# A change to a kernel

A Trainium2 kernel in raw Bass. Each change is traced through the code before it is run; then its result is given, and at the end why.

## The inputs

From the reference program:

~~~python
D_MODEL = 1024
BATCH = 1
SEQ = 128
DEPTH = 1
DEC_BATCH = 1
DEC_SEQ = 128
PAST_LEN = 128
GRID_W = 64
D_S5 = 768
S5_H = 16
N_S5_GROUPS = D_S5 // S5_H
S5_STATE = 64
D_FNET = D_MODEL - D_S5
N_FNET_GROUPS = 4
FNET_GW = D_FNET // N_FNET_GROUPS
N_EXPERTS = 32
TOP_K = 4
D_FF = D_MODEL
SWIGLU_LIMIT = 7.0
SWIGLU_ALPHA = 1.702
RMS_EPS = 1e-6
DT_MIN = 1e-3
DT_MAX = 1e-1
POS_TEMP = 10000.0
kernel_name = 'hymba_s5_fnet_moe_diffusion_step'
_drawn_inputs = setup_inputs
def setup_inputs(seed: int = 0) -> dict:
    key = jax.random.key(seed)
    ks = jax.random.split(key, 32)
    f32 = jnp.float32
    def nrm(k, shape, scale):
        return scale * jax.random.normal(k, shape, f32)
    G, P, H, E, D = N_S5_GROUPS, S5_STATE, S5_H, N_EXPERTS, D_MODEL
    lam_im = jnp.broadcast_to(jnp.pi * jnp.arange(P, dtype=f32), (DEPTH, 2, G, P)) + nrm(ks[7], (DEPTH, 2, G, P), 0.01)
    return {
        'x_prompt': nrm(ks[0], (BATCH, SEQ, D), 1.0),
        'x_sample': nrm(ks[1], (DEC_BATCH, DEC_SEQ, D), 1.0),
        'c': nrm(ks[2], (DEC_BATCH, D), 1.0),
        'state_s5_re': nrm(ks[3], (DEC_BATCH, DEPTH, 2, G, P), 0.3),
        'state_s5_im': nrm(ks[4], (DEC_BATCH, DEPTH, 2, G, P), 0.3),
        'c_ctx': nrm(ks[5], (D,), 1.0),
        'w_ada': nrm(ks[6], (DEPTH, D, 6 * D), D ** -0.5),
        'b_ada': nrm(ks[8], (DEPTH, 6 * D), 0.01),
        'norm1_g': 1.0 + nrm(ks[9], (DEPTH, D), 0.02),
        'w_in': nrm(ks[10], (DEPTH, D, D), D ** -0.5),
        's5_lam_re': -0.5 + nrm(ks[11], (DEPTH, 2, G, P), 0.01),
        's5_lam_im': lam_im,
        's5_log_dt': jax.random.uniform(ks[12], (DEPTH, 2, G), f32, math.log(DT_MIN), math.log(DT_MAX)),
        's5_b_re': nrm(ks[13], (DEPTH, 2, G, P, H), (2 * H) ** -0.5),
        's5_b_im': nrm(ks[14], (DEPTH, 2, G, P, H), (2 * H) ** -0.5),
        's5_c_re': nrm(ks[15], (DEPTH, 2, G, H, P), (2 * P) ** -0.5),
        's5_c_im': nrm(ks[16], (DEPTH, 2, G, H, P), (2 * P) ** -0.5),
        's5_d': nrm(ks[17], (DEPTH, D_S5), 1.0),
        's5_w_glu': nrm(ks[18], (DEPTH, D_S5, D_S5), D_S5 ** -0.5),
        'w_fnet': nrm(ks[19], (DEPTH, N_FNET_GROUPS, FNET_GW, FNET_GW), FNET_GW ** -0.5),
        'w_out': nrm(ks[20], (DEPTH, D, D), D ** -0.5),
        'norm2_g': 1.0 + nrm(ks[21], (DEPTH, D), 0.02),
        'w_router': nrm(ks[22], (DEPTH, D, E), D ** -0.5),
        'b_router': nrm(ks[23], (DEPTH, E), 0.01),
        'w_gate': nrm(ks[24], (DEPTH, E, D, D_FF), D ** -0.5),
        'b_gate': nrm(ks[25], (DEPTH, E, D_FF), 0.01),
        'w_up': nrm(ks[26], (DEPTH, E, D, D_FF), D ** -0.5),
        'b_up': nrm(ks[27], (DEPTH, E, D_FF), 0.01),
        'w_down': nrm(ks[28], (DEPTH, E, D_FF, D), D_FF ** -0.5),
        'b_down': nrm(ks[29], (DEPTH, E, D), 0.01),
        'norm_f_g': 1.0 + nrm(ks[30], (D,), 0.02),
    }
def setup_inputs(seed=0):
    import zlib
    import numpy as np
    out = dict(_drawn_inputs(seed))
    spreads = {}
    factors = {'s5_lam_re': 3.835,
     'b_router': 3.139,
     'b_gate': 8.0,
     'b_up': 8.0,
     'b_down': 8.0,
     'norm_f_g': 2.764}
    for name, (base, spread) in spreads.items():
        noise = np.random.default_rng([zlib.crc32(name.encode()), seed]).standard_normal(out[name].shape)
        drawn = base * np.exp(spread * noise) if base else spread * noise
        out[name] = __import__('jax').numpy.asarray(drawn.astype(out[name].dtype))
    for name, factor in factors.items():
        out[name] = (out[name] * factor).astype(out[name].dtype)
    return out
~~~

## The kernel

This version passes the check below. Parts that the changes do not touch are left out, as marked.

~~~python
import math
from contextlib import ExitStack
import numpy as np
import concourse.bass as bass
from concourse import mybir
F32 = mybir.dt.float32
BF16 = mybir.dt.bfloat16
I32 = mybir.dt.int32
ALU = mybir.AluOpType
ACT = mybir.ActivationFunctionType
AX = mybir.AxisListType
P = 128
D = 1024
L = 128
KD = D // P
CH = 4
NC = L // CH
G = 48
NP = G // 2
HS = 16
ST = 64
DS5 = G * HS
NCT = DS5 // P
TC = 2 * NC
NE = 32
SL_ = 32
NR = NE + 4 * 2 * L // SL_
NRT = NR + 1
HALF = 512
QU = D // 4
MODW = 256
EPS = 1e-6
TWO_PI = 2.0 * math.pi
# ... lines 34 to 36 left out
ROUND_MAGIC = 1.5 * 2.0 ** 23
NSLOT = 12
UNITS_E = 6
SCRATCH = 1024
_C = {}
# ... lines 42 to 46 left out
CW = _w
def constant_tile(w_fnet):
    t = np.zeros((P, CW), np.float32)
    def put(name, a):
        t[:a.shape[0], _C[name][0]:_C[name][0] + a.shape[1]] = a
# ... lines 52 to 69 left out
    put("iota", np.tile(np.arange(256.0), (P, 1)))
    put("eye", np.tile(np.eye(NE), (4, 1)))
# ... lines 72 to 77 left out
def position_table():
    t = np.arange(L)
    q = D // 4
    omega = (np.float32(1.0) / np.float32(10000.0) ** (np.arange(q, dtype=np.float32) / np.float32(q))).astype(np.float32)
    def emb(p):
        a = p.astype(np.float32)[:, None] * omega[None]
        return np.concatenate([np.sin(a), np.cos(a)], -1)
    lat = np.concatenate([emb(t // 64), emb(t % 64)], -1).astype(np.float32)
    return token_rows(np.zeros((L, D), np.float32), lat)
def token_rows(ctx, lat):
    a = np.stack([ctx, lat]).reshape(2, NC, 2, 2, D)
    return a.transpose(3, 0, 1, 2, 4).reshape(P, 2 * D)
def channel_rows(w):
    return w.reshape(3, 8, 2, HS, -1).transpose(0, 2, 1, 3, 4).reshape(DS5, -1)
def by_partition(w, tiles):
    return w.reshape(tiles, P, -1).transpose(1, 0, 2).reshape(P, -1)
def laid_out(x):
# ... lines 95 to 112 left out
    return [("constants", constant_tile(x['w_fnet'])), ("positions", position_table()),
# ... lines 114 to 117 left out
            ("biases", np.tile(biases, (3, 1))), ("w_router", by_partition(x['w_router'][0], KD)),
            ("b_router", x['b_router']), ("w_gate", x['w_gate']), ("w_up", x['w_up']), ("w_down", x['w_down']),
            ("norm_f_g", x['norm_f_g'])]
def build(nc, cst_d, pos_d, x_d, params_d, b_d, c_d, rows_d, skip_d, w_ada, w_in5, w_inf, w_glu, w_out, biases, w_router,
          b_router, w_gate, w_up, w_down, norm_f_g, y_prompt, y_sample, new_re, new_im):
    ctx = ExitStack()
    with ctx:
        BASE = 128 + SCRATCH
        SLOT = 4 * D * 4
        RING = BASE
        A_OFF = RING + 3 * SLOT
        B_OFF = A_OFF + 25344
        C_OFF = B_OFF + 24576
        W_OFF = C_OFF + 24576
        D_OFF = W_OFF + 18432
        U_OFF = D_OFF + 30720
        X_OFF = RING + 11 * SLOT
        HT_OFF = X_OFF + 8192
        F_OFF = RING + NSLOT * SLOT
        def at(name, off, shape, dt=F32):
            n = int(np.prod(shape[1:])) * (2 if dt == BF16 else 4)
            assert off + n <= 229344, name
            return nc.alloc_sbuf_tensor_at(name, shape, dt, offset=off)
        ring = [at(f"ring{i}", RING + i * SLOT, [P, 4, D]) for i in range(NSLOT)]
        HOME = ((9, 10, 6, 5, 4, 3), (7, 8, 1, 2, 0, 11))
        spare = at("spare", D_OFF, [P, 4, D])
        gm = at("gm", A_OFF, [P, 2, G, CH, HS])
        SL = at("SL", A_OFF, [P, NC + 1, 2, 2 * G])
# ... lines 146 to 149 left out
        KK = at("KK", B_OFF, [P, 5, NP, HS])
# ... lines 151 to 153 left out
        T = at("T", B_OFF + 13824, [P, CH, NP, HS])
        Zg = at("Zg", B_OFF + 13824, [P, 3, CH, 8 * HS])
        zT = at("zT", A_OFF, [P, NCT, 256])
        GT = at("GT", C_OFF, [P, 2, NP, P])
        SC = at("SC", C_OFF, [P, 2, 2, NP, 2 * NC])
# ... lines 159 to 166 left out
        U = at("U", U_OFF, [P, NP, TC])
# ... lines 168 to 174 left out
        PT = at("PT", F_OFF, [P, 256])
# ... lines 176 to 183 left out
        CO = F_OFF + 8192 + 6144
        cst = at("cst", CO, [P, CW])
        CB = CO + _C["triu"][0] * 4
# ... lines 187 to 189 left out
        XT = at("XT", CB + 2048, [P, 2, P])
# ... lines 191 to 193 left out
        MD = CO + CW * 4
# ... lines 195 to 206 left out
        GA = MD + 6 * MODW * 4
# ... lines 208 to 227 left out
        END = RING + HOME[0][0] * SLOT
# ... lines 229 to 233 left out
        def C(name, rows=slice(None)):
            a, b = _C[name]
            return cst[rows, a:b]
        ps = ctx.enter_context(nc.psum_tensor("ps", [P, 8, HALF], F32))
        kd_dram = nc.dram_tensor("k_windows", [2, HS, 7 * NP * HS], F32, kind="Internal").ap()
        x_dram = nc.dram_tensor("x_between", [P, 2 * D], F32, kind="Internal").ap()
        mods_dram = nc.dram_tensor("mod_rows_kept", [2, 4, D], F32, kind="Internal").ap()
        S = {}
        def sem(name):
            if name not in S:
                S[name] = ctx.enter_context(nc.semaphore(name))
            return S[name]
        NB = 5
        STAGES = (("m12", 1), ("hT", 4), ("gt0", (6, 0)), ("m1T", (7,)), ("u0", (0, 1)), ("gt0b", (2, 3, 4, 5)), ("gt1", 6),
# ... lines 248 to 251 left out
        for n_, k_ in STAGES:
            first[n_] = len(bank_of)
            for i_ in range(k_ if isinstance(k_, int) else len(k_)):
                b_ = len(bank_of) % NB if isinstance(k_, int) else k_[i_]
                bank_of.append(b_)
                turn_of.append(uses[b_])
                uses[b_] += 1
        bank_full = sem("bank_full")
        bank_drained = [sem(f"bank_drained{b}") for b in range(8)]
        def bank(stage, i=0):
            return ps[:, bank_of[first[stage] + i], :]
        def claim(pe, stage, i=0):
            n = first[stage] + i
            if turn_of[n]:
                pe.wait_ge(bank_drained[bank_of[n]], turn_of[n])
            return bank(stage, i)
        def filled(eng, stage, i=0):
            eng.wait_ge(bank_full, first[stage] + i + 1)
            return bank(stage, i)
        def drained(ins, stage, i=0):
            ins.then_inc(bank_drained[bank_of[first[stage] + i]], 1)
        def emptied(eng, stage, i=0):
            n = first[stage] + i
            eng.wait_ge(bank_drained[bank_of[n]], turn_of[n] + 1)
        OUT = [[ps[:, dq, tau * QU:(tau + 1) * QU] for dq in range(4)] for tau in range(2)]
        pG, pU, pX, pY = (ps[:, b, 0:QU] for b in (4, 5, 6, 7))
        pA, pS, pT = (ps[:, b, QU:2 * QU] for b in (4, 5, 6))
        SPARE = 3
        EARLY = (((1, 0), 0), ((1, 1), 1), ((0, 0), 2), ((0, 1), SPARE), ((2, 0), 2), ((2, 1), 2), ((3, 0), 2), ((3, 1), 0),
# ... lines 281 to 287 left out
        def early_tile(unit):
            h = early_home[unit]
            return spare if h == SPARE else ring[h]
        def early_wait(eng, unit):
            eng.wait_ge(early_in[early_home[unit]], 16 * (early_turn[unit] + 1))
            return early_tile(unit)
        def mod_bank(j):
            b, col = ((5, 0), (7, 0), (6, 0), (6, 1), (7, 0), (5, 0))[j]
            return ps[:, b, col * MODW:(col + 1) * MODW]
        block = ctx.enter_context(nc.Block())
        def tok_rows(j, s):
            b = (j % 2) * 64 + s * 32
            return slice(b, b + 32), j // 2
        def store_tokens(eng, j):
            for s, t in ((0, y_prompt), (1, y_sample)):
                rows, tau = tok_rows(j, s)
                eng.dma_start(t[0].rearrange("(c j) d -> j c d", j=CH)[j], yo[rows, tau, :]).then_inc(sem("y_out"), 16)
        W6 = [(w_gate, 0), (w_gate, 1), (w_up, 0), (w_up, 1), (w_down, 0), (w_down, 1)]
        UNITS = ("g0", "g1", "u0", "u1", "d0", "d1")
        unit_in = [[sem(f"{turn}_expert_{u}_in") for u in UNITS] for turn in ("even", "odd")]
        unit_used = [sem(f"expert_{u}_used") for u in UNITS]
        def slot(turn, i):
            r = ring[HOME[turn][i]][:, :, :]
            if i < 4:
                return r.rearrange("p k c -> p (k c)")
            return r.rearrange("p (q k) c -> p q (k c)", q=2)
        def half_of(w, i):
            if i < 4:
                return w.rearrange("(b p k) c -> b p (k c)", b=2, p=P)[i % 2]
            return w.rearrange("(b q p k) c -> b p q (k c)", b=2, q=2, p=P)[i % 2]
        @block.sync
        def _(sp):
            def load(dst, src, s):
                sp.dma_start(dst, src).then_inc(sem(s), 16)
            def early(unit):
                h, turn = early_home[unit], early_turn[unit]
                if turn:
                    sp.wait_ge(early_used[h], turn)
                sp.dma_start(early_tile(unit)[:, :, :].rearrange("p k c -> p (k c)"), w_ada[unit[0], unit[1]])\
                    .then_inc(early_in[h], 16)
# ... lines 328 to 368 left out
            def prefetch(e, i):
                sp.dma_start(slot(e, i), half_of(W6[i][0][0, e], i)).then_inc(unit_in[e][i], 16)
            sp.wait_ge(sem("mod_sums"), 4)
# ... lines 372 to 403 left out
            def rounds_before(e):
                return sp.value_load(tbl[0:1, bass.ds(e + 2 * NRT, 1)], min_val=1, max_val=NR)
# ... lines 406 to 430 left out
        def loc_out(copy, b, i):
            kb, r, g2 = i // 4, i // 2 % 2, i % 2
            at0 = g2 * G + 16 * kb
            return copy(SL[:, 1:NC + 1, r, at0:at0 + 16], b.rearrange("p (c x) -> p c x", x=16))
        def uc_out(copy, b, tau, n, jj):
            return copy(uc[:, 24 * n:24 * n + 24, 2 * tau + jj, :],
                        b[64 * jj:64 * jj + 64, 0:384].rearrange("p (g h) -> p g h", h=HS))
        def zt_out(copy, b, kb):
            return copy(zT[:, 2 * kb:2 * kb + 2, :].rearrange("p g (j x) -> p j g x", j=CH),
                        b.rearrange("p (j g x) -> p j g x", j=CH, g=2))
        def one_stream(a, s):
            return a.rearrange("p (a s c) -> p a s c", s=2, c=NC)[:, :, s, :]
        def state_rows(copy, t, d):
            rows = slice(64 * d, 64 * d + 64)
            chunks = slice(NC - 1 - t, NC - 5 - t if t < NC - 4 else None, -1) if d else slice(t, t + 4)
            return copy(SC[rows, :, :, :, :].rearrange("p r g k (s c) -> p (r g k s) c", c=NC)[:, :, chunks],
                        SL[rows, t:t + 4, :, :].rearrange("p t r x -> p (r x) t"))
# ... lines 448 to 459 left out
            pool.wait_ge(sem("mod_sums"), 3)
# ... lines 461 to 473 left out
        def _(pe):
            ident = C("ident")
            def tr(out, src):
                k = src.shape[0]
                return pe.transpose(out, src, ident[0:k, 0:k])
            def full(ins):
                ins.then_inc(bank_full, 1)
            def mod_half(j, b_):
                out = mod_bank(j)
                w = early_wait(pe, (j, b_))
                for k in range(4):
                    kk = 4 * b_ + k
                    for q in range(4):
                        ins = pe.matmul(out[32 * q:32 * q + 32, :], cs[:, 2 * kk:2 * kk + 32],
                                        w[:, k, q * MODW:(q + 1) * MODW], start=(kk == 0), stop=(kk == 7 and j < 2),
                                        skip_group_check=True)
                ins.then_inc(early_used[early_home[j, b_]], 1)
                if b_ == 0:
                    return
                if j < 2:
                    pe.wait_ge(early_used[early_home[j, b_]], early_turn[j, b_] + 1)
                    pe.sem_inc(sem("mod_filled"), 1)
                    return
                for q in range(4):
                    ins = pe.matmul(out[32 * q:32 * q + 32, :], ident[:, 32 * q:32 * q + 32], mod[:, j * MODW:(j + 1) * MODW],
                                    start=False, stop=True, skip_group_check=True)
                ins.then_inc(sem("mod_filled"), 1)
            def gt_bank(r, stage, i, at):
                b = claim(pe, stage, i)
                for n in range(4):
                    k = 4 * at + n
                    ins = tr(b[:, n * P:(n + 1) * P], gm[:, r, 2 * k:2 * k + 2, :, :].rearrange("p g j h -> p (g j h)"))
                full(ins)
            def turn_rows(b, j):
                for k in range(2):
                    c0 = j * MODW + k * P
                    ins = tr(b[:, k * P:(k + 1) * P], mod[:, c0:c0 + P])
                return ins
            pe.wait_ge(sem("cst_in"), 16)
            b = claim(pe, "m12")
            for t in range(2):
                wf = C("wfbd")[:, t * P:(t + 1) * P]
                pe.matmul(b[:, t * 256:t * 256 + P], C("ccbd"), wf, start=True, stop=True)
                ins = pe.matmul(b[:, t * 256 + P:(t + 1) * 256], C("nscbd"), wf, start=True, stop=True)
            full(ins)
            pe.wait_ge(sem("cs_ready"), 1)
            mod_half(1, 0)
            mod_half(1, 1)
            pe.wait_ge(sem("h_ready"), 2)
            for i in range(4):
                b = claim(pe, "hT", i)
                for k in range(2):
                    for tau in range(2):
                        ins = tr(b[:, k * 256 + tau * P:k * 256 + (tau + 1) * P],
                                 h_tok[:, tau, (2 * i + k) * P:(2 * i + k + 1) * P])
                full(ins)
            mod_half(0, 0)
            mod_half(0, 1)
            pe.wait_ge(sem("gm_ready"), 1)
            for i in range(2):
                gt_bank(0, "gt0", i, i)
            pe.wait_ge(sem("mod_rows"), 2)
            b = claim(pe, "m1T")
            turn_rows(b[:, 0:256], 1)
            full(turn_rows(b[:, 256:512], 0))
            def project(n):
                for tau in range(2):
                    b = claim(pe, f"u{n}", tau)
                    for k in range(KD):
                        if n == 0 and tau == 0:
                            if k % 4 == 0:
                                pe.wait_ge(sem(f"w5_in{k // 4}"), 16)
                            pe.wait_ge((sem("hT_act"), sem("hT_dve"))[k // 2 % 2], 2 * (k % 2 + 1) + 4 * (k // 4))
                        ins = pe.matmul(b[:, 0:384], hT[:, k, tau * P:(tau + 1) * P], w5[:, k, n * 384:(n + 1) * 384],
                                        start=(k == 0), stop=(k == KD - 1))
                    full(ins)
            project(0)
            pe.wait_ge(bank_drained[6], 1)
            mod_half(2, 0)
            for i in range(4):
                gt_bank(0, "gt0b", i, 2 + i)
            pe.wait_ge(sem("gm_ready"), 2)
            for i in range(6):
                gt_bank(1, "gt1", i, i)
            mod_half(2, 1)
            project(1)
            mod_half(3, 0)
            pe.wait_ge(sem("uc_ready"), 8)
            for i in range(3):
                b = claim(pe, "U", i)
                for n in range(8):
                    k = 8 * i + n
                    ins = tr(b[:, n * 64:(n + 1) * 64], uc[:, 2 * k:2 * k + 2, :, :].rearrange("p g j h -> p (g j h)"))
                full(ins)
            mod_half(3, 1)
            pe.wait_ge(sem("U_ready"), 3)
            pe.wait_ge(sem("GT_ready"), 12)
            pe.wait_ge(sem("bb_ready"), 1)
            for kb in range(3):
                if kb == 2:
                    mod_half(4, 0)
                for r in range(2):
                    banks = [claim(pe, "loc", 4 * kb + 2 * r + g2) for g2 in range(2)]
                    for n in range(8):
                        k = 8 * kb + n
                        for d in range(2):
                            for g2 in range(2):
                                rows = slice(64 * g2, 64 * g2 + 64)
                                u = U[rows, k, :].rearrange("p (s c) -> p s c", c=NC)
                                chunks = u if d == 0 else u[:, :, ::-1]
                                o = banks[g2].rearrange("p (c n s) -> p n s c", n=8, s=2)
                                ins = pe.matmul(o[64 * d:64 * d + 64, n],
                                                GT[rows, r, k, 64 * d:64 * d + 64], chunks, start=True, stop=True)
                                if n == 7 and d == 1:
                                    full(ins)
            pe.wait_ge(sem("wfn_in"), 16)
            b = claim(pe, "uf")
            for t in range(2):
                for k in range(KD):
                    ins = pe.matmul(b[:, t * 256:(t + 1) * 256], wfn[:, k, t * P:(t + 1) * P], hT[:, k, :],
                                    start=(k == 0), stop=(k == KD - 1))
            full(ins)
            mod_half(4, 1)
            pe.wait_ge(sem("ca_ready"), 1)
            pe.wait_ge(sem("ufT_ready"), 1)
            pe.wait_ge(sem("m12_ready"), 1)
            m12 = cst[:, _C["ccbd"][0]:_C["ccbd"][0] + 512]
            for s in range(2):
                b = claim(pe, "Z", s)
                for t in range(2):
                    ins = pe.matmul(b[:, t * 256:(t + 1) * 256], ufT[:, t, s, :], m12[:, t * 256:(t + 1) * 256], start=True, stop=True)
                full(ins)
            for i in range(4):
                b = claim(pe, "K", i)
                for n in range(6):
                    for g2 in range(2):
                        g = 2 * (6 * i + n) + g2
                        for r in range(2):
                            ins = pe.matmul(b[64 * g2:64 * g2 + 48, n * 80:(n + 1) * 80],
                                            bb[:, r, g, :, :].rearrange("p x h -> p (x h)"), ca[:, r, :, g, :],
                                            start=(r == 0), stop=(r == 1))
                full(ins)
            pe.wait_ge(sem("Zs_ready"), 2)
            b = claim(pe, "yf")
            for t in range(2):
                for s in range(2):
                    o = b[:, t * 256:(t + 1) * 256].rearrange("p (j s c) -> p s j c", s=2, c=NC)[:, s]
                    pe.matmul(o, Zs[:, s, t, 0:P], C("cosL"), start=True, stop=False)
                    ins = pe.matmul(o, Zs[:, s, t, P:2 * P], C("sinL"), start=False, stop=True)
            full(ins)
            mod_half(5, 0)
            mod_half(5, 1)
            pe.wait_ge(sem("T_in"), 16 * 8)
            for kb in range(3):
                b = claim(pe, "y", kb)
                for kk in range(8):
                    k = 8 * kb + kk
                    for g2 in range(2):
                        rows = slice(64 * g2, 64 * g2 + 64)
                        pe.matmul(b[rows, kk * 64:(kk + 1) * 64], U[rows, k, :], T[rows, :, k, :],
                                  start=(kk == 0), stop=False, skip_group_check=True)
            pe.wait_ge(sem("mod_sums"), 3)
            pe.wait_ge(sem("gs2_ready"), 1)
            turn_rows(ps[:, 7, 0:256], 3)
            turn_rows(ps[:, 7, 256:512], 4).then_inc(sem("mT_full"), 1)
            pe.wait_ge(sem("route_in"), 16 * 2)
            pe.wait_ge(sem("mT_ready"), 1)
            for k in range(KD):
                pe.matmul(ps[0:2, 6, 0:NE], modT2[:, 0, k, :], wrt[:, k, :], start=(k == 0), stop=False, skip_group_check=True)
            pe.matmul(ps[0:2, 6, 0:NE], C("ones", slice(0, 1))[:, 0:2], brt[:, :], start=False, stop=True,
                      skip_group_check=True).then_inc(sem("lgr_full"), 1)
            pe.wait_ge(sem("lgr_ready"), 2)
            pe.matmul(ps[:, 6, 256:256 + NE + 2], C("ssel", slice(0, 2)), lgr[:, :], start=True, stop=True)\
                .then_inc(sem("lgc_full"), 1)
            pe.wait_ge(sem("states_laid"), NC // 2)
            for kb in range(3):
                b = bank("y", kb)
                for kk in range(8):
                    k = 8 * kb + kk
                    for r in range(2):
                        for g2 in range(2):
                            g = 2 * k + g2
                            ins = pe.matmul(b[64 * g2:64 * g2 + 64, kk * 64:(kk + 1) * 64],
                                            SC[:, r, g2, k, :], ca[:, r, 1:5, g, :],
                                            start=False, stop=(r == 1), skip_group_check=True)
                full(ins)
            pe.wait_ge(sem("state"), NC)
            b = claim(pe, "fin")
            for r in range(2):
                ins = tr(b[0:G, r * P:(r + 1) * P], SL[:, NC, r, 0::2])
            full(ins)
            for kb in range(3):
                pe.wait_ge(sem("z_ready"), kb + 1)
                b = claim(pe, "zT", kb)
                for j in range(CH):
                    ins = tr(b[:, j * P:(j + 1) * P], Zg[:, kb, j, :])
                full(ins)
            pe.wait_ge(sem("wglu_in"), 16)
            pe.wait_ge(sem("zT_ready"), 3)
            for i in range(3):
# ... lines 674 to 682 left out
            def project_out(b, tau, dh, ks, first_k, last_k):
                for k in ks:
                    ins = pe.matmul(b, ycT[:, k, tau * P:(tau + 1) * P], wout[:, k, dh * HALF:(dh + 1) * HALF],
                                    start=(k == first_k), stop=(k == last_k), skip_group_check=True)
                return ins
            def turn_x2(b, tau, i):
                for n in range(4):
                    kt = 4 * i + n
                    ins = tr(b[:, n * P:(n + 1) * P], x_tok[:, tau, kt * P:(kt + 1) * P])
                full(ins)
            def logits(b, tau, i):
                for k in range(4 * i, 4 * i + 4):
                    ins = pe.matmul(b[:, 0:2 * NE], hT[:, k, tau * P:(tau + 1) * P], wrs[:, k, :, :],
                                    start=(k == 0), stop=(k == KD - 1))
                return ins
# ... lines 698 to 705 left out
            pe.wait_ge(sem("mod_sums"), 4)
# ... lines 707 to 727 left out
            full(logits(b, 1, 1))
            for b_ in range(4):
                pe.wait_ge(bank_drained[b_], uses[b_])
                ins = pe.matmul(ps[:, b_, :].rearrange("p (a x) -> p a x", x=64), ident[0:32, :],
                                ident[0:32, 64:128].unsqueeze(1).broadcast_to([32, 8, 64]), start=True, stop=True,
                                skip_group_check=True)
            ins.then_inc(sem("out_cleared"), 1)
            def gather(r):
                pe.wait_ge(sem("sel_ready"), r + 1)
                for tau in range(2):
                    for dq in range(4):
                        ins = pe.matmul(pX[32 * dq:32 * dq + 32, :], sel[:, tau, :],
                                        h2[:, tau, dq * QU:(dq + 1) * QU], start=(tau == 0), stop=(tau == 1),
                                        skip_group_check=True)
                ins.then_inc(sem("gathered"), 1)
            def turn_x(r):
                pe.wait_ge(sem("Xs_ready"), r + 1)
                for n in range(2):
                    ins = tr(pT[:, n * P:(n + 1) * P], Xs[:, n::2])
                ins.then_inc(sem("X_turned"), 1)
# ... lines 748 to 770 left out
            def scatter(r):
                pe.wait_ge(sem("ys_ready"), r + 2)
                pe.wait_ge(sem("selT_ready"), r + 2)
                for tau in range(2):
                    for dq in range(4):
                        rows = slice(32 * dq, 32 * dq + 32)
                        ins = pe.matmul(OUT[tau][dq], selT[rows, tau * P:(tau + 1) * P], ys[rows, :],
                                        start=False, stop=False, skip_group_check=True)
                ins.then_inc(sem("scattered"), 1)
            def expert_round(R, pair, turn):
                def w(i):
                    return ring[HOME[turn][i]]
# ... lines 783 to 831 left out
            def round_start(e):
                return pe.value_load(tbl[0:1, bass.ds(e + 2 * NRT, 1)], min_val=0, max_val=NR)
# ... lines 834 to 840 left out
        def _(act):
            def copy_signal(dst, src, stage, i, s):
                drained(act.copy(dst, src), stage, i)
                emptied(act, stage, i)
                act.sem_inc(sem(s), 1)
# ... lines 846 to 858 left out
            def per_stream(a):
                return a.rearrange("p (k g) -> p g k", g=2).unsqueeze(3).broadcast_to([P, 2, NP, 2])
            def a4(x, r):
                return a4c[:, x, r, :].rearrange("p (g k s) -> p g k s", g=2, s=2)
# ... lines 863 to 875 left out
            def gt_out(r, stage, i, at):
                b = filled(act, stage, i)
                drained(act.copy(GT[:, r, 4 * at:4 * at + 4, :], b.rearrange("p (k x) -> p k x", x=P)), stage, i)
                emptied(act, stage, i)
                act.sem_inc(sem("GT_ready"), 1)
            act.wait_ge(sem("tables_laid"), 6)
            for i in range(2):
                gt_out(0, "gt0", i, i)
            act.wait_ge(sem("modT1_ready"), 2)
            for k in (0, 1, 4, 5):
                b = filled(act, "hT", k // 2)[:, (k % 2) * 256:(k % 2 + 1) * 256]
                for s in range(2):
                    act.activation(one_stream(hT[:, k, :], s), one_stream(b, s), ACT.Identity, scale=modT1[:, 0, k, s:s + 1],
                                   bias=modT1[:, 1, k, s:s + 1]).then_inc(sem("hT_act"), 1)
                if k % 2 == 1:
                    act.wait_ge(sem("hT_act"), 4 * (k // 4 + 1))
                    act.sem_inc(bank_drained[bank_of[first["hT"] + k // 2]], 1)
            def uc_halves(n):
                for tau in range(2):
                    b = filled(act, f"u{n}", tau)
                    uc_out(act.copy, b, tau, n, 0).then_inc(sem("uc_ready"), 1)
                    drained(uc_out(act.copy, b, tau, n, 1), f"u{n}", tau)
                    emptied(act, f"u{n}", tau)
                    act.sem_inc(sem("uc_ready"), 1)
            uc_halves(0)
            for i in range(4):
                gt_out(0, "gt0b", i, 2 + i)
            for i in range(6):
                gt_out(1, "gt1", i, i)
            act.wait_ge(sem("cleared"), 4)
            act.wait_ge(sem("gm_ready"), 2)
            fwd, bwd = slice(0, 64), slice(64, 128)
            act.copy(bb[fwd, :, :, 0, :], gm[fwd, :, :, 3, :]).then_inc(sem("bb_laid"), 1)
            act.copy(bb[bwd, :, :, 1, :], gm[bwd, :, :, 0, :]).then_inc(sem("bb_laid"), 1)
            act.copy(bb[fwd, 0, :, 2, :], gm[fwd, 0, :, 3, :]).then_inc(sem("bb_laid"), 1)
            act.copy(bb[bwd, 0, :, 2, :], gm[bwd, 0, :, 0, :]).then_inc(sem("bb_laid"), 1)
            act.mul(bb[fwd, 1, :, 2, :], gm[fwd, 1, :, 3, :], -1.0).then_inc(sem("bb_laid"), 1)
            act.mul(bb[bwd, 1, :, 2, :], gm[bwd, 1, :, 0, :], -1.0).then_inc(sem("bb_laid"), 1)
            uc_halves(1)
            act.wait_ge(sem("bb_laid"), 6)
            act.sem_inc(sem("bb_ready"), 1)
            for i in range(3):
                b = filled(act, "U", i)
                copy_signal(U[:, 8 * i:8 * i + 8, :], b.rearrange("p (k x) -> p k x", x=TC), "U", i, "U_ready")
            for i in range(1, 12, 2):
                drained(loc_out(act.copy, filled(act, "loc", i), i), "loc", i)
                emptied(act, "loc", i)
                act.sem_inc(sem("loc_ready_act"), 1)
            def mod_sum(j):
                act.wait_ge(sem("mod_filled"), j + 1)
                act.activation(mod[:, j * MODW:(j + 1) * MODW], mod_bank(j), ACT.Identity, bias=1.0 if j == 4 else 0.0)\
                    .then_inc(sem("mod_sums"), 1)
            mod_sum(2)
            mod_sum(3)
            act.wait_ge(sem("ca_ready"), 1)
            b = filled(act, "uf")
            for t in range(2):
                ins = act.copy(ufT[:, t, :, :].rearrange("p s (j c) -> p s j c", c=NC),
                               b[:, t * 256:(t + 1) * 256].rearrange("p (j s c) -> p s j c", s=2, c=NC))
            drained(ins, "uf")
            emptied(act, "uf")
            act.sem_inc(sem("ufT_ready"), 1)
            for s in range(2):
                b = filled(act, "Z", s)
                copy_signal(Zs[:, s, :, :], b.rearrange("p (t x) -> p t x", x=256), "Z", s, "Zs_ready")
            for i in range(4):
                b = filled(act, "K", i)
                copy_signal(KK[:, :, 6 * i:6 * i + 6, :].rearrange("p m k h -> p k m h"),
                            b[:, 0:480].rearrange("p (k m h) -> p k m h", m=5, h=HS), "K", i, "KK_ready")
            lag = NP * HS
            def lay_states(t, halves=2):
                act.wait_ge(sem("state"), t + 3)
                for d in range(halves):
                    state_rows(act.copy, t, d).then_inc(sem("states_laid"), 1)
            def windows_out(g2, x, slots, lags):
                r0 = 64 * g2 + 16 * x
                act.dma_start(kd_dram[g2, :, lags.start * lag:lags.stop * lag],
                              KK[r0:r0 + 16, slots, :, :].rearrange("p m k h -> p (m k h)")).then_inc(sem("kd_out"), 16)
            act.wait_ge(sem("KK_ready"), 4)
            for g2 in range(2):
                windows_out(g2, 0, slice(1, 4), slice(4, 7))
                windows_out(g2, 1, slice(2, 5), slice(0, 3))
            act.wait_ge(sem("skip_added"), 2)
            for g2 in range(2):
                windows_out(g2, 2, slice(0, 1), slice(3, 4))
            b = filled(act, "yf")
            copy_signal(ycT[:, NCT:KD, :], b.rearrange("p (t x) -> p t x", x=256), "yf", 0, "yf_ready")
            lay_states(0)
            act.wait_ge(sem("kd_out"), 16 * 6)
            for g2 in range(2):
                for jj in range(CH):
                    r0 = 64 * g2 + 16 * jj
                    act.dma_start(T[r0:r0 + 16, :, :, :].rearrange("p i k h -> p (i k h)"),
                                  kd_dram[g2, :, (3 - jj) * lag:(7 - jj) * lag]).then_inc(sem("T_in"), 16)
            lay_states(4)
            mod_sum(4)
            for t in (8, 12, 16, 20):
                lay_states(t)
            act.wait_ge(sem("mT_full"), 1)
            mT = ps[:, 7, :].rearrange("p (j k q r) -> p j k q r", j=2, k=2, q=4)
            for j in range(2):
                act.copy(modT2[:, j, :, :].rearrange("p (q k) s -> p k q s", k=2), mT[:, j, :, :, 0:2])\
                    .then_inc(sem("mT_evac"), 1)
            act.wait_ge(sem("mT_evac"), 2)
            act.sem_inc(sem("mT_ready"), 1)
            mod_sum(5)
            act.copy(lgr[:, NE:NE + 2], C("eye", slice(0, 2))[:, 0:2]).then_inc(sem("lgr_ready"), 1)
            act.wait_ge(sem("lgr_full"), 1)
            act.copy(lgr[:, 0:NE], ps[0:2, 6, 0:NE]).then_inc(sem("lgr_ready"), 1)
            lay_states(24)
            act.wait_ge(sem("lgc_full"), 1)
            act.copy(lgc[:, :], ps[:, 6, 256:256 + NE + 2]).then_inc(sem("lgc_ready"), 1)
            lay_states(28, 1)
            for kb in range(3):
                b = filled(act, "y", kb)
                drained(act.activation(Zg[:, kb, :, :].rearrange("p j (k h) -> p k j h", h=HS),
                                       b.rearrange("p (k j h) -> p k j h", j=CH, h=HS), ACT.Gelu_apprx_tanh), "y", kb)
                emptied(act, "y", kb)
                act.sem_inc(sem("z_ready"), 1)
            act.wait_ge(sem("gs2_ready"), 1)
            copy_signal(fso[:, :, :], filled(act, "fin")[0:G, 0:256].rearrange("g (r x) -> g r x", r=2), "fin", 0, "fso_ready")
            for kb in range(3):
                b = filled(act, "zT", kb)
                drained(zt_out(act.copy, b, kb), "zT", kb)
                emptied(act, "zT", kb)
                act.sem_inc(sem("zT_ready"), 1)
            for i in range(3):
                b = filled(act, "glu", i)
                drained(act.activation(ycT[:, 2 * i:2 * i + 2, :], b.rearrange("p (t x) -> p t x", x=256), ACT.Sigmoid),
                        "glu", i)
                emptied(act, "glu", i)
                act.sem_inc(sem("sg_ready"), 1)
            act.activation(ss[:, 2:3], ss[:, 4:5], ACT.Sqrt)
            act.wait_ge(sem("fso_ready"), 1)
            for r, t in ((0, new_re), (1, new_im)):
                for g2 in range(2):
                    act.dma_start(t.rearrange("a b d (k g) p -> (a b g) k d p", g=2)[g2],
                                  fso[NP * g2:NP * g2 + NP, r, :].rearrange("k (d p) -> k d p", d=2))\
                        .then_inc(sem("state_out"), 16)
            def norm2(tau):
                act.wait_ge(sem("x2_ready"), 2 * tau + 2)
                act.activation(h2[:, tau, :], x_tok[:, tau, :], ACT.Square, scale=D ** -0.5, accum_out=ss[:, tau:tau + 1])\
                    .then_inc(sem("ss_ready"), 1)
                act.wait_ge(sem("ss_ready"), 3 + tau)
                act.activation(ss[:, 4 + tau:5 + tau], ss[:, tau:tau + 1], ACT.Sqrt, bias=EPS).then_inc(sem("rms_ready"), 1)
            norm2(0)
# ... lines 1022 to 1028 left out
            def empty_x(r):
                act.wait_ge(sem("gathered"), r + 1)
                act.copy(Xs[:, :], pX).then_inc(sem("Xs_ready"), 1)
# ... lines 1032 to 1055 left out
        def _(dve):
            n_ = [0]
            def link(ins):
                n_[0] += 1
                ins.then_inc(sem("dve_chain"), 1)
                dve.wait_ge(sem("dve_chain"), n_[0])
            def tt(o, a, b_, op):
                link(dve.tensor_tensor(o, a, b_, op))
            v = lambda i: sc[:, i, :]
            dve.wait_ge(sem("params_in"), 16)
# ... lines 1066 to 1075 left out
            link(dve.scalar_tensor_tensor(out=v(6), in0=v(5), scalar=-C3, in1=v(6), op0=ALU.mult, op1=ALU.add))
            link(dve.tensor_scalar(v(6), v(6), 3.1415925, -3.1415925, ALU.min, ALU.max))
            link(dve.tensor_scalar(v(7), v(6), -1.0, None, ALU.mult))
            tt(v(7), v(7), v(6), ALU.max)
            link(dve.tensor_scalar(v(7), v(7), -1.0, math.pi / 2, ALU.mult, ALU.add))
            dve.sem_inc(sem("angle_ready"), 1)
# ... lines 1082 to 1094 left out
            A = lambda r, m: Ap[:, r, m, :]
            tt(A(0, 1), v(4), v(9), ALU.mult)
            tt(A(1, 1), v(4), v(8), ALU.mult)
            def cmul(ore, oim, ar, ai, br, bi, t):
                tt(ore, ar, br, ALU.mult)
                tt(t, ai, bi, ALU.mult)
                tt(ore, ore, t, ALU.subtract)
                tt(oim, ar, bi, ALU.mult)
                tt(t, ai, br, ALU.mult)
                tt(oim, oim, t, ALU.add)
# ... lines 1105 to 1127 left out
            def mod_rows(j, gain=None):
                dve.wait_ge(sem("mod_filled"), (2, 1)[j])
                m = mod[:, j * MODW:(j + 1) * MODW]
                tt(m, mod_bank(j), m, ALU.add)
                if gain is not None:
                    link(dve.scalar_tensor_tensor(out=m, in0=m, scalar=1.0, in1=gains[:, gain, :], op0=ALU.add, op1=ALU.mult))
                dve.sem_inc(sem("mod_rows"), 1)
# ... lines 1135 to 1186 left out
            def both(step):
                return SL[:, step, :, :]
# ... lines 1189 to 1210 left out
            def residual(tau, dh, stage, i=0):
                h = slice(dh * HALF, (dh + 1) * HALF)
                b = filled(dve, stage, i)
                tt(otmp[:, :], b, rb[:, 0, h], ALU.mult)
                dve.sem_inc(bank_drained[bank_of[first[stage] + i]], 1)
                tt(x_tok[:, tau, h], x_tok[:, tau, h], otmp[:, :], ALU.add)
                dve.sem_inc(sem("x2_ready"), 1)
            def scales(tau):
                dve.wait_ge(sem("rms_ready"), 2 + tau)
                link(dve.reciprocal(ss[:, 6 + tau:7 + tau], ss[:, 4 + tau:5 + tau]))
                tt(rsm[:, tau, :], lgc[:, NE:NE + 2], ss[:, 6 + tau:7 + tau].broadcast_to([P, 2]), ALU.mult)
            def modulate(tau):
                dve.wait_ge(sem("hg_ready"), tau + 1)
                for b_ in range(2):
                    h = slice(b_ * HALF, (b_ + 1) * HALF)
                    for kk in range(2):
                        natural = lambda a: a.rearrange("p (r kk k) -> p r kk k", kk=2, k=2)[:, :, kk, :]
                        link(dve.scalar_tensor_tensor(out=h2[:, tau, h].rearrange("p (kk r k) -> p kk r k", kk=2, k=2)[:, kk],
                                                      in0=natural(h_mid[:, h]), scalar=ss[:, 6 + tau:7 + tau],
                                                      in1=natural(rb[:, 1, h]), op0=ALU.mult, op1=ALU.add))
                    dve.sem_inc(sem("h2_ready"), 1)
            def logits(tau):
                b = filled(dve, f"lg{tau}")
                link(dve.scalar_tensor_tensor(out=lg[:, tau, :], in0=b[:, 0:NE], scalar=rsm[:, tau, 0:1], in1=lgc[:, 0:NE],
                                              op0=ALU.mult, op1=ALU.add))
                link(dve.scalar_tensor_tensor(out=lg[:, tau, :], in0=b[:, NE:2 * NE], scalar=rsm[:, tau, 1:2],
                                              in1=lg[:, tau, :], op0=ALU.mult, op1=ALU.add))
                dve.sem_inc(bank_drained[bank_of[first[f"lg{tau}"]]], 1)
# ... lines 1239 to 1253 left out
            for tau in range(2):
                link(dve.max(m8[:, tau, :], lg[:, tau, :]))
            wide = lambda a: a.broadcast_to([P, 2, NE])
            fourth = wide(m8[:, :, 3:4])
# ... lines 1258 to 1262 left out
            link(dve.tensor_copy(eq[0][:, :, :], rank[:, :, :]))
            a_, b_ = eq
            for sft in (1, 2, 4, 8, 16):
                dve.tensor_copy(b_[:, :, 0:sft], a_[:, :, 0:sft])
                tt(b_[:, :, sft:NE], a_[:, :, sft:NE], a_[:, :, 0:NE - sft], ALU.add)
                a_, b_ = b_, a_
            link(dve.tensor_reduce(r1c[:, 0:2], gt[:, :, :], AX.X, ALU.add))
            tt(a_[:, :, :], a_[:, :, :], wide(r1c[:, 0:2].unsqueeze(2)), ALU.add)
# ... lines 1271 to 1278 left out
            b = filled(dve, "rk")
            link(dve.tensor_scalar(cnt[:, 0:1], b[0:NE, 64:65], 1.0, None, ALU.max))
            link(dve.tensor_scalar(full_rounds[:, :], C("iota", slice(0, NE))[:, 0:8], float(SL_), cnt[:, 0:1],
                                   ALU.mult, ALU.is_lt))
# ... lines 1283 to 1297 left out
            def bias_row(e):
                dve.tensor_copy(selb[:, :], cst[0:96, bass.ds(e + _C["eye"][0], 1)].broadcast_to([96, SL_]))\
                    .then_inc(sem("selb_ready"), 1)
# ... lines 1301 to 1314 left out
            def expert_of(r):
                e = dve.value_load(tbl[0:1, bass.ds(r, 1)], min_val=0, max_val=NE - 1)
                base = dve.value_load(tbl[0:1, bass.ds(r + NRT, 1)], min_val=0, max_val=256 - SL_)
                return e, cst[:, bass.ds(base + lo, SL_)]
            def select(r):
                e, slots = expert_of(r)
                for tau in range(2):
                    ins = dve.tensor_scalar(sel[:, tau, :], slots, rank[:, tau, bass.ds(e, 1)], None, ALU.is_equal)
                ins.then_inc(sem("sel_ready"), 1)
                return e
            def select_weighted(r):
                e, slots = expert_of(r)
                for tau in range(2):
                    ins = dve.tensor_scalar(selw[:, tau, :, :], slots.unsqueeze(1).broadcast_to([P, 4, SL_]),
                                            rank[:, tau, bass.ds(e, 1)], comb[:, tau, bass.ds(e, 1)],
                                            ALU.is_equal, ALU.mult)
                ins.then_inc(sem("selw_ready"), 1)
            with dve.Fori(0, total) as R:
# ... lines 1333 to 1337 left out
                dve.wait_ge(unit_used[3], R + 1)
                dve.tensor_scalar(upc[:, :], pU, 7.0, -7.0, ALU.min, ALU.max).then_inc(sem("upc_ready"), 1)
                dve.wait_ge(sem("upc_ready"), R + 1)
                dve.wait_ge(sem("gcl_ready"), R + 1)
# ... lines 1342 to 1368 left out
_OUTS = [(1, L, D), (1, L, D), (1, 1, 2, G, ST), (1, 1, 2, G, ST)]
def kernel(**inputs):
# ... lines 1371 to 1374 left out
    for name, a in laid_out({k: np.asarray(v) for k, v in inputs.items()}):
        a = np.ascontiguousarray(a)
        arrays[f"in_{name}"] = a
        args.append(nc.dram_tensor(f"in_{name}", a.shape, mybir.dt.from_np(a.dtype), kind="ExternalInput").ap())
    for i, shape in enumerate(_OUTS):
        args.append(nc.dram_tensor(f"out_{i}", shape, F32, kind="ExternalOutput").ap())
# ... lines 1381 to 1384 left out
~~~

## The check

Each version is built for the chip and then run in the instruction-level simulator with its race detector on. The run must end, and the outputs must be finite and agree with the reference within bounds. A version can fail by a data race, a semaphore race, a deadlock, NaN or inf, wrong values, a read of memory that it has not written, or a refusal by the build. The simulator fills memory that was never written with NaN and refuses most reads of bytes that still belong to an earlier tile.

## Change 1, to the kernel above

~~~diff
--- before.py
+++ after.py
@@ -549,15 +549,12 @@
                     full(ins)
             project(0)
             pe.wait_ge(bank_drained[6], 1)
-            mod_half(2, 0)
             for i in range(4):
                 gt_bank(0, "gt0b", i, 2 + i)
             pe.wait_ge(sem("gm_ready"), 2)
             for i in range(6):
                 gt_bank(1, "gt1", i, i)
-            mod_half(2, 1)
             project(1)
-            mod_half(3, 0)
             pe.wait_ge(sem("uc_ready"), 8)
             for i in range(3):
                 b = claim(pe, "U", i)
@@ -565,13 +562,10 @@
                     k = 8 * i + n
                     ins = tr(b[:, n * 64:(n + 1) * 64], uc[:, 2 * k:2 * k + 2, :, :].rearrange("p g j h -> p (g j h)"))
                 full(ins)
-            mod_half(3, 1)
             pe.wait_ge(sem("U_ready"), 3)
             pe.wait_ge(sem("GT_ready"), 12)
             pe.wait_ge(sem("bb_ready"), 1)
             for kb in range(3):
-                if kb == 2:
-                    mod_half(4, 0)
                 for r in range(2):
                     banks = [claim(pe, "loc", 4 * kb + 2 * r + g2) for g2 in range(2)]
                     for n in range(8):
@@ -593,7 +587,6 @@
                     ins = pe.matmul(b[:, t * 256:(t + 1) * 256], wfn[:, k, t * P:(t + 1) * P], hT[:, k, :],
                                     start=(k == 0), stop=(k == KD - 1))
             full(ins)
-            mod_half(4, 1)
             pe.wait_ge(sem("ca_ready"), 1)
             pe.wait_ge(sem("ufT_ready"), 1)
             pe.wait_ge(sem("m12_ready"), 1)
@@ -621,8 +614,9 @@
                     pe.matmul(o, Zs[:, s, t, 0:P], C("cosL"), start=True, stop=False)
                     ins = pe.matmul(o, Zs[:, s, t, P:2 * P], C("sinL"), start=False, stop=True)
             full(ins)
-            mod_half(5, 0)
-            mod_half(5, 1)
+            for j in range(2, 6):
+                for b_ in range(2):
+                    mod_half(j, b_)
             pe.wait_ge(sem("T_in"), 16 * 8)
             for kb in range(3):
                 b = claim(pe, "y", kb)
@@ -925,8 +919,6 @@
                 act.wait_ge(sem("mod_filled"), j + 1)
                 act.activation(mod[:, j * MODW:(j + 1) * MODW], mod_bank(j), ACT.Identity, bias=1.0 if j == 4 else 0.0)\
                     .then_inc(sem("mod_sums"), 1)
-            mod_sum(2)
-            mod_sum(3)
             act.wait_ge(sem("ca_ready"), 1)
             b = filled(act, "uf")
             for t in range(2):
@@ -967,10 +959,12 @@
                     r0 = 64 * g2 + 16 * jj
                     act.dma_start(T[r0:r0 + 16, :, :, :].rearrange("p i k h -> p (i k h)"),
                                   kd_dram[g2, :, (3 - jj) * lag:(7 - jj) * lag]).then_inc(sem("T_in"), 16)
-            lay_states(4)
+            for t in (4, 8, 12, 16):
+                lay_states(t)
+            mod_sum(2)
+            mod_sum(3)
+            lay_states(20)
             mod_sum(4)
-            for t in (8, 12, 16, 20):
-                lay_states(t)
             act.wait_ge(sem("mT_full"), 1)
             mT = ps[:, 7, :].rearrange("p (j k q r) -> p j k q r", j=2, k=2, q=4)
             for j in range(2):
~~~

### Trace

1. The hunks, in order.
 - PE, after `project(0)`: `mod_half(2, 0)`, `mod_half(2, 1)` and `mod_half(3, 0)` are removed. They touch PSUM bank 6, `early_in`, `early_used` and `mod_filled`. The wait `bank_drained[6] >= 1` stays.
 - PE, after stage "U": `mod_half(3, 1)` is removed (bank 6).
 - PE, in "loc": `mod_half(4, 0)` at kb == 2 is removed (bank 7).
 - PE, after "uf": `mod_half(4, 1)` is removed (bank 7).
 - PE, after "yf": the two calls for j = 5 become a loop over j = 2..5 and b_ = 0, 1 (banks 6, 6, 7, 5).
 - ACT, after "loc": `mod_sum(2)` and `mod_sum(3)` are removed.
 - ACT, after the T DMAs: the order is now lay_states 4, 8, 12, 16; mod_sum 2, 3; lay_states 20; mod_sum 4. It was lay_states 4; mod_sum 4; lay_states 8 to 20.

2. Counts of `mod_filled`. PE runs j = 1 (value 1), j = 0 (value 2), then j = 2, 3, 4, 5 (values 3, 4, 5, 6). ACT's `act.wait_ge(sem("mod_filled"), j + 1)` asks 3, 4, 5, 6 for j = 2 to 5. Each value still means that j is complete. `mod_rows` asks `(2, 1)[j]`, which is met before the moved block. The counts agree.

3. Counts of `mod_sums`. ACT still increments in the order 2, 3, 4, 5, so the value 3 means j = 4 done and 4 means j = 5 done. PE waits 3 before `turn_rows(ps[:, 7, 0:256], 3)`, and the printed waits of Pool (3) and SP (4) keep their meaning.

4. Weight tiles. The printed part of `EARLY` puts (0,0), (2,0), (2,1) and (3,0) in home 2, and (1,0) and (3,1) in home 0. PE consumes in the order 2,0; 2,1; 3,0; 3,1, which is the order of those entries. `early` waits `early_used[h] >= turn`, and each `mod_half` raises it once, on its last matmul. So home 2 is refilled after (2,0) and again after (2,1), and no tile is overwritten early.

5. Can PE wait for a load that sits behind a blocked `early` on SP? PE now passes `wfn_in` ("uf") before `mod_half(2, 0)`. SP blocks at early (2,1) until (2,0) is used. If the `wfn` load followed that on SP, PE and SP would wait on each other for ever. The SP lines 328 to 368 are left out, and so is the engine that issues `wfn`. The question stays open; the verdict cannot rest on it.

6. Can ACT and PE wait on each other through the new order? PE enters the block after "yf", which needs `Zs_ready`. ACT gives that before its T DMAs. Inside the block PE waits only for `early_in`. ACT's lay_states(16) waits `state >= 19`; the printed lines do not make that recurrence wait for mod sums. `T_in` comes from ACT before the moved sums. No cycle is visible here. The `states_laid` calls keep their number.

7. Accumulation bits. `start=(kk == 0)` on j = 3 clears the bits of all of bank 6 in each quadrant. By then j = 2 has had its last matmul, the identity with `ident` and `mod`, since PE matmuls complete in program order. Its data stay, because only bits are cleared. The arithmetic is right.

8. Earlier owners of the banks. Bank 6 held "gt0" i = 0, and the wait `bank_drained[6] >= 1` still stands before the block. Bank 5 held "gt0b" i = 3, covered by `GT_ready >= 12`. Bank 7 held "m1T", which is evacuated before ACT's `modT1_ready` wait, and that wait precedes the uc copies PE waits for. All closed.

9. Who reads bank 6 while j = 3 is written? `mod_bank(2)` is `ps[:, 6, 0:256]` and `mod_bank(3)` is `ps[:, 6, 256:512]`: one 2 KiB bank, and both use all four quadrants. ACT's `mod_sum(2)` reads the first half once `mod_filled >= 3`. PE raises it to 3 on the last matmul of (2,1), and its next instructions are those of `mod_half(3, 0)`, writing the other half. Before them PE waits only for `early_in[2]`, which depends on SP and on PE's own `early_used`. No ACT increment is waited for.

10. Was that ordered before? `mod_sum(2)` used to stand after the "loc" evacuations. The last of those, i = 11, needs `filled(act, "loc", 11)`, and PE fills "loc" after `mod_half(3, 1)`. So the whole of j = 3 was in bank 6 before ACT read j = 2. The move removes that chain: ACT now passes "loc", "uf", "Z", "K" and "yf", all of which PE fills before it starts j = 2.

11. Does the delay on ACT order it instead? ACT reaches `mod_sum(2)` after lay_states(16), that is `state >= 19`. That says nothing of PE's j = 3. PE for its part may be held by the 2 MiB refills of home 2, each issued only after the previous unit is used, so the 32 array passes and refills of j = 3 spread over several microseconds after `mod_filled` reaches 3. The read can fall before, inside or after them. The Trainium skill's PSUM page says that a TensorE write and a ScalarE read in one bank and quadrant collide even at disjoint columns, and asks for semaphores by bank and quadrant.

12. The other pairs. `mod_sum(3)` reads bank 6 after value 4, while PE is in bank 7 (j = 4). PE's next writes to bank 6 are the `lgr` matmuls, behind `mod_sums >= 3`. `mod_sum(4)` reads bank 7 while PE is in bank 5, and the next write to bank 7 waits `mod_sums >= 3`. These are ordered. The in-place write of `mod` by `mod_sum(j)` follows the identity matmul that reads the same columns.

13. Weighing. The fault in printed code is ACT's read of bank 6 for j = 2 against PE's write of bank 6 for j = 3, with no wait between them. It needs bank granularity in the detector or a real overlap, so a pass remains possible. A deadlock through SP's order cannot be decided from the printed lines. The forecast is a PSUM bank conflict.

Verdict before the run: it fails with a data race (chance of passing: 36 in 100).

### Result

The version failed with a data race.

~~~text
PsumBankConflict: PSUM bank conflict (core 0): PE WRITE(ps) and the earlier Activation READ(ps) both use PSUM bank 6, partitions 0-31, and nothing orders them: the earlier instruction is Activation instruction #95 and engine PE is only synchronized with Activation instructions through #65.
Prior Instruction I-2094 : ACT Activation wait:S[mod_filled]>=3 out=[dt.float32@mod_110_set+512:[[1536, 128], [1, 256]]] in=[dt.float32@ps_set+3072:[[4096, 128], [1, 256]], 0, 1, 0] func=ActivationFunctionType.Identity  update:S[mod_sums]++1
Current Instruction I-982 :  PE Matmult wait:S[early_in2]>=64 out=[dt.float32@ps_set+3328:[[4096, 32], [1, 256]]] in=[dt.float32@ring2_51_set:[[4096, 128], [1, 256]], dt.float32@cs_140_set:[[46, 128], [1, 32]]] start_tensor_calc=True stop_tensor_calc=False tile_size=(128, 32) tile_position=(0, 0) 
~~~

## Trying a fix

Step 9 found this: Activation #95 is `mod_sum(2)`, reading bank 6 at `ps`+3072; I-982 is PE's first matmul of `mod_half(3, 0)`, at +3328. PE, synchronized only through #65, needs `mod_sums >= 1` before j = 3, which keeps the moved block. Step 12 closes the other pairs.

~~~diff
--- before.py
+++ after.py
@@ -616,4 +616,6 @@
             full(ins)
             for j in range(2, 6):
+                if j == 3:
+                    pe.wait_ge(sem("mod_sums"), 1)
                 for b_ in range(2):
                     mod_half(j, b_)
~~~

The first increment of `mod_sums` comes from `mod_sum(2)` itself, so its read completes before PE writes bank 6 again. The failed run had ACT's read before that write, so the wait can be met. `mod_sum(3)` needs `mod_filled >= 4`, after the wait, so no semaphore race follows. A later fault may hide in left-out lines: a cycle from `lay_states(20)` standing before `mod_sum(4)`, or weight refills. A pass is likelier. Chance of passing: 82 in 100.

The patched version passed the check.

The pass confirms that the added wait can be met and that no second fault showed in the simulator; the patched version was not run on a chip. The patch cures the fault: `mod_sum(2)` has finished reading bank 6 before the matmuls of j = 3 write there. It holds j = 3, and all that PE does after it, until ACT has finished that read and all the compute that stands before it on ACT, `lay_states(16)` with its wait for `state >= 19` included. It keeps every moved call where the change put it.

## Why change 1 failed

The rule goes by bank and 32-partition quadrant, not by columns: the Trainium skill's PSUM page states it, and the message names bank 6, partitions 0-31. Before the change, `mod_sum(2)` stood after the "loc" evacuations, and PE fills "loc" after `mod_half(3, 1)`, so j = 3 was complete before that read. By that page a chip is exposed too: an overlapping pair raises `PSUM_COLLISION` and the read mostly returns wrong data. Whether the two overlap in time on a chip was not run.

The trace in hindsight. The forecast was right, by the real cause: step 9 found the pair and step 10 named the lost protection. Step 11 has one false count: "the 32 array passes" of j = 3 are 36 matmuls, 2 x 4 x 4 on weights plus 4 with `ident`; the conclusion stands. Step 4 is inexact: for j >= 2 the second half raises `early_used` on its last weight matmul, and the four `ident` matmuls follow it; they do not read the tile, so its conclusion stands. Step 13's doubt is settled: the detector reports the pair at bank and partition level with disjoint columns. Step 5's deadlock doubt rested on left-out SP lines; the message shows PE reaching `mod_half(3, 0)`, and the patched version, with the same order of PE's matmuls and one more wait, passed. Step 8's evacuation of "m1T" also rested on left-out lines.

To carry over. When PSUM evacuations and the matmuls that fill them are moved together, check which accumulators share a bank and a 32-partition quadrant, and whether two engines' accesses there are still ordered: either the reader of one waits until its neighbour's matmuls are done, or those matmuls wait for the read.
